# A change to a kernel

A Trainium2 kernel in Tile. Each change is traced through the code before it is run; then its result is given, and at the end why.

## The inputs

From the reference program:

~~~python
D_MODEL = 1024
BATCH = 1
SEQ = 512
DEPTH = 1
D_MIX = D_MODEL
D_CONF = D_MIX // 4
D_ATT = D_MIX // 4
D_SC = D_MIX // 4
D_POOL = D_MIX - D_CONF - D_ATT - D_SC
HEAD_DIM = 64
N_ATT_HEADS = D_ATT // HEAD_DIM
CONF_KERNEL = 31
SC_KERNEL = 3
POOL_WINDOWS = (2, 4, 8, 16)
N_POOL_GROUPS = len(POOL_WINDOWS)
POOL_GROUP_DIM = D_POOL // N_POOL_GROUPS
D_FF = 4 * D_MODEL
D_PLE = 256
Q_BLOCK = 128
EPS = 1e-6
SPLITS = (2 * D_CONF, D_ATT, D_ATT, D_ATT, N_ATT_HEADS, D_SC, D_SC, D_SC, D_POOL)
D_IN = sum(SPLITS)
SPLIT_IDX = tuple(int(s) for s in np.cumsum(SPLITS)[:-1])
HQ_A = 8
HKV_A = 2
DH_A = 64
WINDOW = 128
BLOCK_A = 128
H_B = 4
DK_B = 128
DV_B = 256
GK_RANK = 16
GATE_NORMALIZER = 16.0
CHUNK_B = 64
SUB_B = 16
D_FF_2 = 2816
CONV_W = 3
QA_W = HQ_A * DH_A
KVA_W = HKV_A * DH_A
QKB_W = H_B * DK_B
VB_W = H_B * DV_B
SPLITS_2 = (QA_W, KVA_W, KVA_W, QKB_W, QKB_W, VB_W, VB_W, GK_RANK, D_MODEL, D_MODEL)
_drawn_inputs = setup_inputs
def setup_inputs(seed=0):
    out = dict(first_inputs(seed))
    for name, value in second_inputs(seed + 1).items():
        if name != "x":
            out[name + "_2"] = value
    return out
def setup_inputs(seed=0):
    import zlib
    import numpy as np
    out = dict(_drawn_inputs(seed))
    spreads = {}
    factors = {'b_forget': 8.0,
     'conf_ln_g': 3.285,
     'conf_ln_b': 8.0,
     'pool_scale': 2.877,
     'g_ple_pre': 5.432,
     'ln_mix_g_2': 3.074,
     'q_norm_g_2': 8.0,
     'k_norm_g_2': 8.0,
     'sinks_2': 200.0,
     'b_gk_2': 7.726,
     'gla_norm_g_2': 7.176,
     'ln_ffn_g_2': 2.71,
     'conv_b_2': 8.0}
    for name, (base, spread) in spreads.items():
        noise = np.random.default_rng([zlib.crc32(name.encode()), seed]).standard_normal(out[name].shape)
        drawn = base * np.exp(spread * noise) if base else spread * noise
        out[name] = jnp.asarray(drawn.astype(out[name].dtype))
    for name, factor in factors.items():
        out[name] = (out[name] * factor).astype(out[name].dtype)
    return out
~~~

## The kernel

This version passes the check below. Parts that the changes do not touch are left out, as marked.

~~~python
from contextlib import ExitStack
import numpy as np
import concourse.bacc as bacc
import concourse.bass as bass
import concourse.tile as tile
from concourse import mybir
from concourse.bass_utils import run_bass_kernel_spmd
F32 = mybir.dt.float32
F32R = mybir.dt.float32r
BF16 = mybir.dt.bfloat16
U8 = mybir.dt.uint8
AF = mybir.ActivationFunctionType
ALU = mybir.AluOpType
AX = mybir.AxisListType
P = 128
S = 512
D = 1024
KT = D // P
NB = S // P
EPS = 1e-6
NEG = -1.0e30
CONF_KERNEL = 31
POOL_WINDOWS = (2, 4, 8, 16)
D_FF = 4096
HT = D_FF // P
D_FF_2 = 2816
HT2 = D_FF_2 // P
HCUT = (0, 11, 22, 32)
LEVELS = (64, 32, 16, 8, 4, 2, 1)
Z1 = dict(conf_a=0, conf_b=256, q=512, k=768, v=1024, f=1280, sc_h=1284, sc_b=1540, sc_c=1796, pool=2052)
Z2 = dict(qa=0, ka=512, va=640, qb=768, kb=1280, vb=1792, rb=2816, gk=3840, ga=3856, gb=4880)
_PRM = [
    ("g_mix_post", 8), ("g_mlp_pre", 8), ("g_mlp_post", 8), ("g_ple_pre", 8), ("g_ple_post", 8),
    ("g_mix_pre", 8), ("conf_dw", 2 * CONF_KERNEL), ("conf_ln_g", 2), ("conf_ln_b", 2), ("w_sc", 6),
    ("pool_scale", 2), ("b_forget", 4), ("pool_inv", 2), ("pool_cnt", 32),
    ("ln_mix_g", 8), ("gq", 1), ("gk", 1), ("sinks", 8), ("b_gk", 4), ("gla_g", 2), ("ln_ffn_g", 8),
    ("conv_w", 3 * HT2), ("conv_b", HT2),
]
PRM = {}
_o = 0
for _n, _w in _PRM:
    PRM[_n] = (_o, _w)
    _o += _w
NPRM = _o
def _range(c, n=P):
    return tuple(range(c, c + n))
def weight_plan():
    plan = []
    def chunk(name, blocks, pool=False):
        plan.append((name, blocks, pool))
    def kouter(name, tiles, ks, per=2, pool=0):
        for n, i in enumerate(range(0, len(ks), per)):
            chunk(name, [(k, c) for k in ks[i : i + per] for c in tiles], pool and n % pool == pool - 1)
    def mtile(name, c, ks, per=8, pool=False):
        for i in range(0, len(ks), per):
            chunk(name, [(k, c) for k in ks[i : i + per]], pool)
    k8 = list(range(8))
    z = Z1
    kouter("w_in", [_range(z["conf_b"]), _range(z["conf_a"]), _range(z["conf_b"] + P), _range(z["conf_a"] + P)], k8, 1)
    for i in range(2):
        chunk("w_in", [(k, _range(z["v"], 260)) for k in range(4 * i, 4 * i + 4)])
    for n in ("q", "k"):
        for t in range(2):
            mtile("w_in", _range(z[n] + t * P), k8, pool=t == 0)
    for t in range(2):
        for n in ("sc_c", "sc_h", "sc_b"):
            mtile("w_in", _range(z[n] + t * P), k8, pool=n != "sc_h")
    for t in range(2):
        mtile("w_in", _range(z["pool"] + t * P), k8, pool=t == 0)
    chunk("w_conf_pw", [(k, _range(m * P)) for m in range(2) for k in range(2)])
    kouter("w_out", [_range(m * P) for m in range(4)], [4, 5, 6, 7, 2, 3, 0, 1])
    for m in range(4, 8):
        mtile("w_out", _range(m * P), k8)
    def ple(i):
        chunk("w_ple_proj", [(k, _range(m * P)) for m in range(4 * i, 4 * i + 4) for k in range(2)])
    ple(0)
    kouter("w_up", [_range(i * P) for i in range(4)], k8, pool=2)
    for c in range(len(HCUT) - 1):
        for m in range(max(4, HCUT[c]), HCUT[c + 1]):
            mtile("w_up", _range(m * P), k8)
        for m in range(8):
            mtile("w_down", _range(m * P), list(range(HCUT[c], HCUT[c + 1])), 6)
    ple(1)
    kouter("w_ple_gate", [_range(i * P) for i in range(4)], k8, pool=2)
    for m in range(4, 8):
        mtile("w_ple_gate", _range(m * P), k8, pool=m != 5)
    z = Z2
    kouter("w_in_2", [_range(z["qa"] + j * 64, 64) + _range(z["qa"] + (4 + j) * 64, 64) for j in range(4)], k8, pool=2)
    kouter("w_in_2", [_range(z["gk"], 16) + _range(z["va"]) + _range(z["vb"], 256)], k8)
    mtile("w_in_2", _range(z["ka"]), k8)
    def head(h):
        if h:
            chunk("w_in_2", [(k, _range(z["vb"] + 256 * h, 256)) for k in range(4)])
            chunk("w_in_2", [(k, _range(z["vb"] + 256 * h, 256)) for k in range(4, 8)])
        mtile("w_in_2", _range(z["qb"] + h * P), k8)
        mtile("w_in_2", _range(z["kb"] + h * P), k8)
    def gate(h):
        for m in (2 * h, 2 * h + 1):
            mtile("w_in_2", _range(z["rb"] + m * P), k8)
    head(0)
    head(1)
    gate(0)
    gate(1)
    head(2)
    gate(2)
    head(3)
    gate(3)
    for m in range(8):
        mtile("w_in_2", _range(z["ga"] + m * P), k8)
        if m % 2 == 0:
            chunk("w_branch_a_2", [(k, _range(i * P)) for i in (m, m + 1) for k in range(4)])
    for m in range(8):
        mtile("w_in_2", _range(z["gb"] + m * P), k8)
    for m in range(8):
        mtile("w_branch_b_2", _range(m * P), k8)
    kouter("w_out_2", [_range(i * P) for i in range(4)], k8)
    for m in range(4, 8):
        mtile("w_out_2", _range(m * P), k8)
    kouter("w_ffn_in_2", [_range(0), _range(D_FF_2), _range(P), _range(D_FF_2 + P)], k8)
    for half in range(2):
        for i in range(HT2 // 2 * half, HT2 // 2 * (half + 1)):
            if i >= 2:
                mtile("w_ffn_in_2", _range(i * P), k8)
                mtile("w_ffn_in_2", _range(D_FF_2 + i * P), k8)
        for m in range(8):
            mtile("w_ffn_out_2", _range(m * P), list(range(HT2 // 2 * half, HT2 // 2 * (half + 1))), 6)
    return plan
PLAN = weight_plan()
CHUNK_COLS = [sum(len(c) for _, c in blocks) for _, blocks, _ in PLAN]
NWT = sum(CHUNK_COLS) * P
WMAX = max(CHUNK_COLS)
RAW_BUFS = 3
SPL_BUFS = 3
LOAD_AHEAD = 4
SPLIT_AHEAD = 2
class SumSq:
    def __init__(self, bd):
        self.bd, self.parts = bd, []
        self.a = None
    def add(self, src, scale=1.0, last=False, eng=None):
        bd = self.bd
        if self.a is None:
            self.a = bd.sp.tile([P, S], F32, tag="acc", name=bd.name("acc"), bufs=2)
# ... lines 144 to 146 left out
        q = bd.sp.tile([P, S], F32, tag="sq", name=bd.name("sq"), bufs=2)
# ... lines 148 to 153 left out
    def warm(self, dep):
        bd = self.bd
        w = bd.sp.tile([P, 1], F32, tag="warm", name=bd.name("warm"), bufs=1)
        bd.nc.scalar.activation(w, dep, AF.Sqrt, bias=bd.eps, scale=0.0)
class Builder:
    def __init__(self, tc, A, ctx):
        self.tc, self.nc, self.A, self.ctx = tc, tc.nc, A, ctx
        self.n = 0
        self.const = ctx.enter_context(tc.tile_pool(name="const", bufs=1))
        self.wp = ctx.enter_context(tc.tile_pool(name="wp", bufs=1))
        self.sp = ctx.enter_context(tc.tile_pool(name="sp", bufs=1))
        self.raws, self.spl = [], []
        self.wpos = 0
        self.clock, self.tasks = 0.0, []
    def name(self, s):
        self.n += 1
        return f"{s}_{self.n}"
    def load_consts(self):
        nc, A, c = self.nc, self.A, self.const
        def ld(n, shape, dt=F32):
            t = c.tile(shape, dt, name=n)
            nc.scalar.dma_start(t, A[n])
            return t
        warm = c.tile([P, 1], F32, name="warm0")
# ... lines 178 to 182 left out
        self.ones = c.tile([P, P], F32, name="ones")
        nc.vector.memset(self.ones, 1.0)
        self.eps = c.tile([P, 1], F32, name="eps")
        nc.vector.memset(self.eps, EPS)
    def load_more_consts(self):
        nc, A, c = self.nc, self.A, self.const
        def ld(n, shape, dt=F32):
            t = c.tile(shape, dt, name=n)
            nc.sync.dma_start(t, A[n])
            return t
        tmp = self.wp.tile([P, WMAX], F32, tag="raw", name="masks", bufs=RAW_BUFS)
        nc.sync.dma_start(tmp[:, :960], A["masks"])
        self.identb = c.tile([P, P], BF16, name="identb")
        nc.vector.tensor_copy(self.identb, self.ident)
        self.cmask = c.tile([P, P], BF16, name="cmask")
        nc.vector.tensor_copy(self.cmask, tmp[:, 0:128])
        self.smask = c.tile([P, 256], BF16, name="smask")
        nc.vector.tensor_copy(self.smask, tmp[:, 128:384])
        self.lmask = c.tile([P, 7 * 256 + 512], U8, name="lmask")
        for i, (o, w) in enumerate([(384 + 64 * i, 64) for i in range(7)] + [(832, 128)]):
            nc.vector.tensor_copy(
                self.lmask[:, i * 256 : i * 256 + NB * w].rearrange("p (c k) -> p c k", c=NB),
                tmp[:, o : o + w].rearrange("p (c k) -> p c k", c=1).to_broadcast([P, NB, w]),
            )
        self.wgk = ld("wgk", [16, 512])
        self.hconf = c.tile([P, 2 * CONF_KERNEL], F32, name="hconf")
        nc.vector.tensor_scalar(self.hconf, self.p("conf_dw"), 0.5, None, ALU.mult)
        self.hlg = c.tile([P, 2], F32, name="hlg")
        nc.vector.tensor_scalar(self.hlg, self.p("conf_ln_g"), 0.5, None, ALU.mult)
        self.hlb = c.tile([P, 2], F32, name="hlb")
        nc.vector.tensor_scalar(self.hlb, self.p("conf_ln_b"), 0.5, None, ALU.mult)
        self.hple = c.tile([P, 8], F32, name="hple")
        nc.vector.tensor_scalar(self.hple, self.p("g_ple_post"), 0.5, None, ALU.mult)
        self.gqk = c.tile([P, 1], F32, name="gqk")
        nc.vector.tensor_tensor(self.gqk, self.p("gq"), self.p("gk"), ALU.mult)
    def p(self, n, i=None, w=1):
        o, tot = PRM[n]
        if i is None:
            return self.prm[:, o : o + tot]
        return self.prm[:, o + i : o + i + w]
    def _dma(self, i):
        cols = CHUNK_COLS[i]
        off = sum(CHUNK_COLS[:i]) * P
        raw = self.wp.tile([P, WMAX], F32, tag="raw", name=f"raw{i}", bufs=RAW_BUFS)
        self.nc.sync.dma_start(
            raw[:, :cols], self.A["wst"][off : off + cols * P].rearrange("(p c) -> p c", p=P)
        )
        self.raws.append(raw)
    def _split(self, i):
        nc = self.nc
        cols = CHUNK_COLS[i]
        hi = self.wp.tile([P, WMAX], F32R, tag="whi", name=f"whi{i}", bufs=SPL_BUFS)
        lo = self.wp.tile([P, WMAX], F32R, tag="wlo", name=f"wlo{i}", bufs=SPL_BUFS)
        raw = self.raws[i]
        with self.tc.high_priority():
            nc.scalar.activation(hi[:, :cols], raw[:, :cols], AF.Copy)
            eng = nc.gpsimd if PLAN[i][2] else nc.vector
            eng.tensor_tensor(lo[:, :cols], raw[:, :cols], hi[:, :cols].bitcast(F32), ALU.subtract)
        self.spl.append((hi, lo))
    def prefetch(self):
        while len(self.raws) < min(len(PLAN), self.wpos + LOAD_AHEAD):
            self._dma(len(self.raws))
        while len(self.spl) < min(len(PLAN), self.wpos + SPLIT_AHEAD):
            self._split(len(self.spl))
    def nextw(self):
        i = self.wpos
        self.wpos += 1
        self.prefetch()
        while len(self.raws) <= i:
            self._dma(len(self.raws))
        while len(self.spl) <= i:
            self._split(len(self.spl))
        hi, lo = self.spl[i]
        out, c = [], 0
        for _, cols in PLAN[i][1]:
            out.append((hi[:, c : c + len(cols)], lo[:, c : c + len(cols)]))
            c += len(cols)
        return out
    def spawn(self, delay, gen):
        task = [self.clock + delay, gen]
        self.tasks.append(task)
        return task
    def tick(self, us):
        self.clock += us
        for task in list(self.tasks):
            if task[0] <= self.clock:
                self._step(task)
    def _step(self, task):
        d = next(task[1], None)
        if d is None:
            self.tasks.remove(task)
        else:
            task[0] = self.clock + d
    def finish(self, task):
        while task in self.tasks:
            self._step(task)
    def mm3(self, ps, w, x, first, last):
        mm = self.nc.tensor.matmul
        (wh, wl), (xh, xl) = w, x
        mm(ps, wl, xh, start=first, stop=False)
        mm(ps, wh, xh, start=False, stop=False)
        mm(ps, wh, xl, start=False, stop=last)
    def mm3_tok(self, ps, x, w, first, last):
        mm = self.nc.tensor.matmul
        (wh, wl), (xh, xl) = w, x
        mm(ps, xh, wl, start=first, stop=False)
        mm(ps, xh, wh, start=False, stop=False)
        mm(ps, xl, wh, start=False, stop=last)
    def mm(self, *a, **k):
        self.nc.tensor.matmul(*a, **k)
    def kouter(self, nm, xs, ks=range(8), per=2):
        pss = [self.mmps() for _ in range(nm)]
        ks = list(ks)
        mm = self.nc.tensor.matmul
        for i in range(0, len(ks), per):
            w = self.nextw()
            for a, k in enumerate(ks[i : i + per]):
                first, last = i + a == 0, i + a == len(ks) - 1
                xh, xl = xs[k]
                for m in range(nm):
                    wh, wl = w[a * nm + m]
                    mm(pss[m], wl, xh, start=first, stop=False)
                    mm(pss[m], wh, xh, start=False, stop=False)
                self.tick(nm * 0.43)
                for m in range(nm):
                    wh, wl = w[a * nm + m]
                    mm(pss[m], wh, xl, start=False, stop=last)
                self.tick(nm * 0.215)
        return pss
    def mtile(self, xs, ks=range(8), per=8):
        ps = self.mmps()
        ks = list(ks)
        for i in range(0, len(ks), per):
            w = self.nextw()
            for a, k in enumerate(ks[i : i + per]):
                self.mm3(ps, w[a], xs[k], i + a == 0, i + a == len(ks) - 1)
                self.tick(0.645)
        return ps
    def split(self, src, hi, lo, scale=None):
        nc = self.nc
        h32 = hi.bitcast(F32)
        if scale is None:
            nc.scalar.activation(hi, src, AF.Copy)
            nc.vector.tensor_tensor(lo, src, h32, ALU.subtract)
        else:
            nc.scalar.activation(hi, src, AF.Copy if isinstance(scale, float) else AF.Identity, scale=scale)
            nc.vector.scalar_tensor_tensor(lo, src, scale, h32, ALU.mult, ALU.subtract)
    def rstd_tok(self, parts, scale, sel=None, n=1, tag="rc", ptag="aux"):
# ... lines 331 to 333 left out
        for i, a in enumerate(parts):
            for b in range(NB):
                self.mm(
                    ps[:, b * n : (b + 1) * n], a[:, b * P : (b + 1) * P], sel, start=(i == 0 and b == 0),
                    stop=(i == len(parts) - 1), skip_group_check=True,
                )
        r = self.sp.tile([P, NB * n], F32, tag=tag, name=self.name(tag), bufs=3)
# ... lines 341 to 343 left out
    def bcast(self, r, ptag="aux"):
        nc = self.nc
        ps = self.aux("bc", ptag)
        dg = self.sp.tile([P, S], F32, tag="dg", name=self.name("dg"), bufs=1)
        idb = self.ident.rearrange("p (o k) -> p o k", o=1).to_broadcast([P, 2, P])
        for i in range(2):
            s = slice(i * 256, i * 256 + 256)
            rb = r[:, 2 * i : 2 * i + 2].rearrange("p (b o) -> p b o", o=1).to_broadcast([P, 2, P])
            nc.vector.tensor_tensor(dg[:, s].rearrange("p (b k) -> p b k", b=2), idb, rb, ALU.mult)
            self.mm(ps[:, s], self.ones, dg[:, s], start=True, stop=True)
        return ps
    def bcast_sb(self, r, ptag="aux"):
        ps = self.bcast(r, ptag)
        R = self.sp.tile([P, S], F32, tag="rst", name=self.name("R"), bufs=2)
        self.nc.scalar.activation(R, ps, AF.Copy)
        return R
    def rchain(self, sq, scale, ptag="aux"):
        self.rc = self.rstd_tok(sq.parts, scale, ptag=ptag)
        yield 1.2
        self.R = self.bcast_sb(self.rc, ptag)
    def sumsq(self):
        return SumSq(self)
    def pair(self, pool, tag, bufs):
        hi = pool.tile([P, S], F32R, tag=tag + "h", name=self.name(tag + "h"), bufs=bufs)
        lo = pool.tile([P, S], F32R, tag=tag + "l", name=self.name(tag + "l"), bufs=bufs)
        return hi, lo
    def psum_phase(self, ctx, name, **tags):
        self.banks = {}
        for tag, bufs in tags.items():
            pool = self.tc.tile_pool(name=name + tag, bufs=bufs, space=bass.MemoryType.PSUM, reuse_waits="tile")
            self.banks[tag] = ctx.enter_context(pool)
    def aux(self, what, tag="aux"):
        return self.banks[tag].tile([P, S], F32, tag=tag, name=self.name(what))
    def mmps(self):
        return self.aux("mm", "mm")
    def post_norm(self, sq, mg, gpost, gpre, spill=None, fill=None):
# ... lines 380 to 382 left out
        V, SC = nc.vector, nc.scalar
        E = mybir.EngineType
        with self.tc.manual_schedule(engines={E.DVE, E.Activation, E.PE}):
# ... lines 386 to 389 left out
            R = self.bcast(r)
            ev += fill
            for m in range(8):
# ... lines 393 to 395 left out
                V.tensor_tensor(self.h[m], self.h[m], mg[m], ALU.add)
                hi, lo = self.pair(self.xp, "x", 8)
                xs.append((hi, lo))
                SC.activation(hi, self.h[m], AF.Identity, scale=self.p(gpre, m))
                if m:
                    self.lo_split(m - 1, xs, gpre)
                if spill is not None:
                    nc.sync.dma_start(spill[m], self.h[m])
            self.lo_split(7, xs, gpre)
        for m in range(8):
            sq2.add(self.h[m], eng=nc.gpsimd)
        return xs, sq2
    def lo_split(self, m, xs, gpre):
        hi, lo = xs[m]
        self.nc.vector.scalar_tensor_tensor(lo, self.h[m], self.p(gpre, m), hi.bitcast(F32), ALU.mult, ALU.subtract)
    def block1_mixer(self):
        nc, A = self.nc, self.A
        V, SC = nc.vector, nc.scalar
        hip = self.tc.high_priority
        with self.tc.tile_pool(name="m1", bufs=1) as pl, ExitStack() as ctx:
            self.psum_phase(ctx, "ps1", mm=4, lg=2, pt=1, aux=1)
            def t(tag, bufs, shape=None, dt=F32):
                return pl.tile(shape or [P, S], dt, tag=tag, name=self.name(tag), bufs=bufs)
            xs = []
            sq = self.sumsq()
            for k in range(8):
                hi, lo = self.pair(self.xp, "x", 8)
                self.split(self.h[k], hi, lo, self.p("g_mix_pre", k))
                xs.append((hi, lo))
            for k in range(8):
                sq.add(self.h[k], last=(k == 7))
            rc = self.rstd_tok(sq.parts, 1.0 / D)
            R = self.bcast_sb(rc)
# ... lines 429 to 442 left out
            wpool = t("wpool", 1, [P, 256])
            nc.sync.dma_start(wpool, A["wpool"])
            one256 = t("one256", 1, [P, P])
            V.memset(one256, 1.0 / 256.0)
            w = self.nextw() + self.nextw()
            vtok = t("vtok", 1, [P, NB, 256])
            lf = t("lf", 1, [P, NB, 4])
# ... lines 450 to 467 left out
            for b in range(NB):
                self.mm(psc[:, b * P : (b + 1) * P], lfp[:, b, :], self.ucat, start=(b == 0), stop=False, skip_group_check=True)
                for b2 in range(b + 1, NB):
                    self.mm(psc[:, b2 * P : (b2 + 1) * P], lfp[:, b, :], self.ones, start=False, stop=(b2 == NB - 1 and b == NB - 2), skip_group_check=True)
            qh = [t("u", 8, [65, S]) for _ in range(4)]
            kh = [t("u", 8, [65, S]) for _ in range(4)]
# ... lines 474 to 482 left out
            for hp in range(2):
                po = self.aux("po")
                for h in (2 * hp, 2 * hp + 1):
                    pT = t("pT", 1, [P, NB, S])
                    for qb in range(NB):
                        n = (qb + 1) * P
                        lg = self.aux("lg", "lg")
                        self.mm(lg[:, :n], qh[h][:, qb * P : n], kh[h][:, :n], start=True, stop=False, skip_group_check=True)
                        self.mm(lg[:, qb * P : n], self.identb, self.cmask, start=False, stop=True, skip_group_check=True)
                        nm = t("nm", 4, [P, 4])
                        V.tensor_reduce(nm[:, 0:1], lg[:, :n], AX.X, ALU.max)
# ... lines 494 to 501 left out
                        SC.activation(
                            pT[:, : qb + 1, qb * P : n], pt[:, :n].rearrange("p (k q) -> p k q", k=qb + 1), AF.Copy
                        )
                    o = 64 * (h % 2)
                    for kb in range(NB):
                        self.mm(
                            po[o : o + 64, kb * P :], vtok[:, kb, 64 * h : 64 * h + 64], pT[:, kb, kb * P :],
                            start=(kb == 0), stop=(kb == NB - 1), skip_group_check=True,
                        )
                mix[2 + hp] = self.pair(self.xp, "x", 8)
                self.split(po, *mix[2 + hp])
            for i in range(2):
                pc = self.mtile(xs)
# ... lines 515 to 530 left out
                V.tensor_tensor(y, y, bR, ALU.mult)
                mix[4 + i] = self.pair(pl, "mix", 4)
                self.split(y, *mix[4 + i])
            for i in range(2):
                pv = self.mtile(xs)
# ... lines 536 to 561 left out
                ps = self.mmps()
                self.mm(ps, wpool[:, i * P : (i + 1) * P], d, start=True, stop=True)
                mix[6 + i] = self.pair(pl, "mix", 4)
                self.split(ps, *mix[6 + i], self.p("pool_scale", i))
            us = []
            for i in range(2):
                up = conv[i]
                u = t("cu", 2)
                V.tensor_scalar(u, up[:, 0:S], self.hconf[:, i * 31 : i * 31 + 1], None, ALU.mult)
                for j in range(1, CONF_KERNEL):
                    V.scalar_tensor_tensor(u, up[:, j : j + S], self.hconf[:, i * 31 + j : i * 31 + j + 1], u, ALU.mult, ALU.add)
                us.append(u)
            pm = self.aux("pm", "lg")
            for i in range(2):
                self.mm(pm, one256, us[i], start=(i == 0), stop=(i == 1))
            sq = self.sumsq()
            for i in range(2):
                V.tensor_tensor(us[i], us[i], pm, ALU.subtract)
                sq.add(us[i], last=(i == 1))
            Rc = self.bcast(self.rstd_tok(sq.parts, 1.0 / 256, ptag="lg"), "lg")
            ys = []
            for i in range(2):
                u = us[i]
                V.tensor_tensor(u, u, Rc, ALU.mult)
                th = t("s", 4)
                SC.activation(th, u, AF.Tanh, scale=self.hlg[:, i : i + 1], bias=self.hlb[:, i : i + 1])
                V.tensor_scalar(u, u, self.p("conf_ln_g", i), self.p("conf_ln_b", i), ALU.mult, ALU.add)
                V.scalar_tensor_tensor(th, th, 1.0, u, ALU.add, ALU.mult)
                pr = (t("u", 8, dt=F32R), t("u", 8, dt=F32R))
                self.split(th, *pr, 0.5)
                ys.append(pr)
            w = self.nextw()
            for m in range(2):
                ps = self.aux("pw", "lg")
                for k in range(2):
                    self.mm3(ps, w[2 * m + k], ys[k], k == 0, k == 1)
                mix[m] = self.pair(self.xp, "x", 8)
                self.split(ps, *mix[m])
            mg = [self.mgp.tile([P, S], F32, tag="mg", name=self.name("mg"), bufs=8) for _ in range(8)]
            sq = self.sumsq()
            def evac(m, ps):
                sq.add(ps, last=(m == 7))
                SC.activation(mg[m], ps, AF.Copy)
            pss = self.kouter(4, mix, [4, 5, 6, 7, 2, 3, 0, 1])
            for m in range(4):
                evac(m, pss[m])
            for m in range(4, 8):
                evac(m, self.mtile(mix))
        return sq, mg
    def block1_mlp(self, sq, mg, spill):
        nc, A = self.nc, self.A
        V, SC = nc.vector, nc.scalar
        hip = self.tc.high_priority
        with self.tc.tile_pool(name="f1", bufs=1, reuse_waits="tile") as pl, ExitStack() as ctx:
            self.psum_phase(ctx, "ps2", mm=6, aux=2)
            ctx.enter_context(self.tc.manual_schedule(engines={mybir.EngineType.PE}))
            def t(tag, bufs, shape=None, dt=F32):
                return pl.tile(shape or [P, S], dt, tag=tag, name=self.name(tag), bufs=bufs)
            p_ = [self.pair(pl, "p", 2) for _ in range(2)]
            for k in range(2):
                pT = t("s", 3)
                nc.sync.dma_start(pT, A["pT"][k])
                self.split(pT, *p_[k])
            pe = []
            def ple_proj():
                w = self.nextw()
                for m in range(4):
                    ps = self.mmps()
                    for k in range(2):
                        self.mm3(ps, w[2 * m + k], p_[k], k == 0, k == 1)
                    e = t("pe", 8)
                    pe.append(e)
                    yield lambda e=e, ps=ps: SC.activation(e, ps, AF.Copy)
            xs, sq = self.post_norm(sq, mg, self.p("g_mix_post"), "g_mlp_pre", fill=ple_proj)
            mg = [self.mgp.tile([P, S], F32, tag="mg", name=self.name("mg"), bufs=8) for _ in range(8)]
            def up_evac(ps):
                a = t("s", 3)
                V.scalar_tensor_tensor(a, ps, 0.0, R, ALU.max, ALU.mult)
                SC.activation(a, a, AF.Square)
                pr = self.pair(pl, "hid", HCUT[1])
                self.split(a, *pr)
                return pr
            hid = {}
            rt = self.spawn(19.0, self.rchain(sq, 1.0 / D))
            pss = self.kouter(4, xs)
            pss.append(self.mtile(xs))
            self.finish(rt)
            R = self.R
            sq = self.sumsq()
            for i, ps in enumerate(pss):
                hid[i] = up_evac(ps)
            for c in range(len(HCUT) - 1):
                ks = range(HCUT[c], HCUT[c + 1])
                for m in ks:
                    if m >= 5:
                        hid[m] = up_evac(self.mtile(xs))
                for m in range(8):
                    ps = self.mtile(hid, ks, 6)
                    if c == 0:
                        SC.activation(mg[m], ps, AF.Copy)
                    else:
                        V.tensor_tensor(mg[m], mg[m], ps, ALU.add)
                    if c == len(HCUT) - 2:
                        sq.add(mg[m], last=(m == 7))
            xs, sq = self.post_norm(sq, mg, self.p("g_mlp_post"), "g_ple_pre", fill=ple_proj)
            rt = self.spawn(19.0, self.rchain(sq, 1.0 / D))
            pss = self.kouter(4, xs)
            pss.append(self.mtile(xs))
            self.finish(rt)
            R = self.R
            sq = self.sumsq()
            def gate_evac(m, ps):
                a = t("s", 3)
                V.tensor_tensor(a, ps, R, ALU.mult)
                SC.activation(a, a, AF.Tanh, scale=0.5)
                V.scalar_tensor_tensor(pe[m], a, 1.0, pe[m], ALU.add, ALU.mult)
                sq.add(pe[m], 0.5, last=(m == 7), eng=nc.gpsimd)
            for m, ps in enumerate(pss):
                gate_evac(m, ps)
# ... lines 681 to 683 left out
    def block2_mixer(self, xs, sq, spill):
        nc, A = self.nc, self.A
        V, SC = nc.vector, nc.scalar
        hp = self.tc.high_priority
        with ExitStack() as ctx:
            pl = ctx.enter_context(self.tc.tile_pool(name="m2", bufs=1, reuse_waits="tile"))
            self.psum_phase(ctx, "ps3", mm=4, gl=2, sw=2)
            gctx = ctx.enter_context(ExitStack())
            gl = gctx.enter_context(self.tc.tile_pool(name="m2g", bufs=1, reuse_waits="tile"))
            def t(tag, dt=F32):
                return (pl if tag in "wy" else gl).tile([P, S], dt, tag=tag, name=self.name(tag), bufs=BUFS2[tag])
            def g_(tag, bufs, shape, dt=F32):
                return gl.tile(shape, dt, tag=tag, name=self.name(tag), bufs=bufs)
            def tok_group(dst, n, per):
                pss = [self.mmps()[:, :n] for _ in range(NB)]
                for i in range(0, 8, per):
                    w = self.nextw()
                    for a in range(per):
                        k = i + a
# ... lines 703 to 712 left out
            R = self.bcast_sb(rc, "gl")
# ... lines 714 to 724 left out
            for j in range(4):
# ... lines 726 to 729 left out
                for n in range(NB):
                    c = n * 8 + j * 2
                    self.mm(pr_[:, c : c + 2], sq[:, n * P : (n + 1) * P], self.bsel, start=True, stop=True)
            ps = self.mtile(xs)
            with hp():
# ... lines 735 to 737 left out
            rq = self.sp.tile([P, 32], F32, tag="rq", name="rq", bufs=1)
# ... lines 739 to 742 left out
            dg = self.sp.tile([P, S], F32, tag="dg", name=self.name("dg"), bufs=1)
            pk = self.aux("pk", "sw")
            for b in range(NB):
                s = slice(b * P, (b + 1) * P)
                for g in range(2):
                    V.tensor_scalar(dg[:, g * 256 : g * 256 + P], self.ident, rk[:, 2 * b + g : 2 * b + g + 1], None, ALU.mult)
                    self.mm(pk[64 * g : 64 * g + 64, s], self.ones[:, :64], dg[:, g * 256 : g * 256 + P], start=True, stop=True)
            V.scalar_tensor_tensor(zk, zk, self.gqk, pk, ALU.mult, ALU.mult)
            ya = [t("ya") for _ in range(4)]
            def head_in(h):
# ... lines 753 to 765 left out
                ps = self.aux("gk", "gl")
                self.mm(ps, self.wgk[:, h * P : (h + 1) * P], gkT, start=True, stop=True)
                l1 = t("gt")
                SC.activation(l1, ps, AF.Abs, bias=self.p("b_gk", h))
# ... lines 770 to 777 left out
            def gla_head(h, q, k, b, vh):
# ... lines 779 to 781 left out
                for c in range(NB):
                    s = slice(c * P, (c + 1) * P)
                    self.mm(ps[:, s], k[:, s], q[:, s], start=True, stop=True)
                V.copy_predicated(at, self.lmask[:, 7 * 256 :], ps)
                for li, B in enumerate(LEVELS):
                    nb = S // (2 * B)
                    def halves(x):
                        v = x.rearrange("p (n two b) -> p n two b", two=2, b=B)
                        return v[:, :, 0, :], v[:, :, 1, :]
                    def packed(x):
                        return x.rearrange("p (n b) -> p n b", b=B)
# ... lines 793 to 807 left out
                    for c in range(NB):
                        self.mm(ps[:, c * 64 : c * 64 + 64], kt[:, c * P : (c + 1) * P], eq[:, c * 64 : c * 64 + 64], start=True, stop=True)
                    V.copy_predicated(halves(at)[1], packed(self.lmask[:, li * 256 : li * 256 + 256]), packed(ps[:, :256]))
                qe = t("gt")
# ... lines 812 to 829 left out
                for c in range(NB - 1):
                    ps = self.aux("lv", "gl")
                    self.mm(ps[:, :256], kT[:, c * P : (c + 1) * P], vh[c], start=True, stop=True)
                    s = g_("st", 3, [P, 256])
                    if c == 0:
# ... lines 835 to 840 left out
                for e in range(2):
                    po = self.aux("po", "gl")
                    for c in range(NB):
                        s = slice(c * P, (c + 1) * P)
                        if c:
                            self.mm(po[:, s], st[c][:, e * P : (e + 1) * P], qe[:, s], start=True, stop=False)
                        self.mm(po[:, s], vh[c][:, e * P : (e + 1) * P], at[:, s], start=(c == 0), stop=True)
                    sq.add(po, last=(e == 1))
                    o = t("gt")
# ... lines 850 to 856 left out
            def head_gate(h):
                for e in range(2):
                    ps = self.mtile(xs)
                    z_, th = t("gz"), t("y")
                    with hp():
                        V.tensor_tensor(z_, ps, R, ALU.mult)
                        SC.activation(th, z_, AF.Tanh, scale=0.5)
                    V.scalar_tensor_tensor(th, th, 1.0, z_, ALU.add, ALU.mult)
                    y.append(th)
            def swa_block(n):
# ... lines 867 to 870 left out
                for jj in range(2):
# ... lines 872 to 875 left out
                    for j in range(2):
                        for g in range(2):
                            self.mm(
                                lgs[g][:, j * 256 : j * 256 + wd], zq[2 * jj + j][64 * g : 64 * g + 64, n * P : (n + 1) * P],
                                zk[64 * g : 64 * g + 64, (n + 1) * P - wd : (n + 1) * P], start=True, stop=False,
                            )
                        for g in range(2):
                            self.mm(lgs[g][:, j * 256 : j * 256 + wd], self.identb, self.smask[:, k0:], start=False, stop=True)
                    for g in range(2):
                        V.tensor_reduce(mx[:, g:4:2], lgs[g].rearrange("p (j k) -> p j k", j=2)[:, :, :wd], AX.X, ALU.max)
# ... lines 886 to 911 left out
                for g in range(2):
                    for part in parts:
                        self.mm(
                            po[64 * g : 64 * g + 64, :], vt[:, n - 1 + part, 16 + 64 * g : 16 + 64 * g + 64], pts[2 * g + part],
                            start=(part == parts[0]), stop=(part == 1), skip_group_check=True,
                        )
                for j in range(4):
                    SC.activation(ya[j][:, n * P : (n + 1) * P], po[:, j * P : (j + 1) * P], AF.Copy)
            def sig_gate():
                ps = self.mtile(xs)
                g = t("w")
                with hp():
                    V.tensor_tensor(g, ps, R, ALU.mult)
                    SC.activation(g, g, AF.Tanh, scale=0.5)
                return g
# ... lines 927 to 943 left out
            for j in range(4):
                pr = (t("w", F32R), t("w", F32R))
                self.split(ya[j], *pr)
                ya2.append(pr)
            ga = []
            for m in range(8):
                g = sig_gate()
                if m % 2 == 0:
                    w = self.nextw()
                ps = self.mmps()
                for k in range(4):
# ... lines 955 to 959 left out
            mp = ctx.enter_context(self.tc.tile_pool(name="m2m", bufs=1, reuse_waits="tile"))
            hp2 = self.ctx.enter_context(self.tc.tile_pool(name="hp2", bufs=1, side="right", reuse_waits="tile"))
            for m in range(8):
                h = hp2.tile([P, S], F32, name=f"hb{m}")
# ... lines 964 to 966 left out
            for i in range(8):
                pr = self.pair(self.xp, "x", 8) if i >= 2 else self.pair(mp, "yb", 2)
                self.split(y[i], *pr, 0.5)
                yb.append(pr)
            mr = []
            for m in range(8):
# ... lines 973 to 975 left out
                V.tensor_tensor(ga[m], ga[m], g, ALU.add)
                pr = self.pair(mp, "mr", 8)
                self.split(ga[m], *pr, 0.5)
                mr.append(pr)
            sq = self.sumsq()
            xs2 = []
            def evac(m, ps):
                V.tensor_tensor(self.h[m], self.h[m], ps, ALU.add)
                pr = self.pair(self.xp, "x", 8)
                self.split(self.h[m], *pr, self.p("ln_ffn_g", m))
                xs2.append(pr)
                sq.add(self.h[m], last=(m == 7))
# ... lines 988 to 992 left out
    def block2_ffn(self, xs, sq):
        nc, A = self.nc, self.A
        V, SC = nc.vector, nc.scalar
        with self.tc.tile_pool(name="f2", bufs=1, reuse_waits="tile") as pl, ExitStack() as ctx:
            self.psum_phase(ctx, "ps4", mm=7, aux=1)
            def t(tag, bufs, shape=None, dt=F32):
                return pl.tile(shape or [P, S], dt, tag=tag, name=self.name(tag), bufs=bufs)
            hid = []
            def evac(i, pa, pu):
# ... lines 1002 to 1008 left out
                th = t("th", 2)
                SC.activation(th, c, AF.Tanh, scale=0.5)
                V.scalar_tensor_tensor(c, th, 1.0, c, ALU.add, ALU.mult)
                V.tensor_tensor(th, pu, R, ALU.mult)
                V.tensor_tensor(c, c, th, ALU.mult)
                pr = self.pair(pl, "hid", HT2 // 2 + 1)
                self.split(c, *pr, 0.5)
                hid.append(pr)
            pss = self.kouter(4, xs)
            R = self.bcast_sb(self.rstd_tok(sq.parts, 1.0 / D))
            evac(0, pss[0], pss[1])
            evac(1, pss[2], pss[3])
            for half in range(2):
                ks = range(HT2 // 2 * half, HT2 // 2 * (half + 1))
                for i in ks:
                    if i >= 2:
                        pa = self.mtile(xs)
                        pu = self.mtile(xs)
                        evac(i, pa, pu)
                for m in range(8):
                    ps = self.mtile(hid, ks, 6)
                    V.tensor_tensor(self.h[m], self.h[m], ps, ALU.add)
                    if half:
                        nc.sync.dma_start(A["out"][m], self.h[m])
BUFS2 = dict(w=16, ya=4, qkb=8, at=2, gt=4, gz=2, y=8)
def build(tc, A):
    nc = tc.nc
    with ExitStack() as ctx:
        bd = Builder(tc, A, ctx)
        dr = ctx.enter_context(tc.tile_pool(name="dr", bufs=1, space=bass.MemoryType.DRAM))
        spill = [dr.tile([P, S], F32, name=f"spill{m}") for m in range(8)]
        bd.xp = ctx.enter_context(tc.tile_pool(name="xp", bufs=1))
        bd.load_consts()
        with tc.tile_pool(name="hp", bufs=1) as hp, tc.tile_pool(name="mgp", bufs=1) as bd.mgp:
            bd.h = []
            for k in range(8):
                h = hp.tile([P, S], F32, name=f"h{k}")
                nc.sync.dma_start(h, A["xT"][k])
                bd.h.append(h)
                bd._dma(k)
            sq, mg = bd.block1_mixer()
            xs, sq = bd.block1_mlp(sq, mg, spill)
        xs, sq = bd.block2_mixer(xs, sq, spill)
        bd.block2_ffn(xs, sq)
        assert bd.wpos == len(PLAN)
def _layout(i):
    f = np.float32
    g = {k: np.asarray(v) for k, v in i.items()}
    W = {
        "w_in": g["w_in"][0], "w_conf_pw": g["w_conf_pw"][0], "w_out": g["w_out"][0], "w_up": g["w_up"][0],
        "w_down": g["w_down"][0], "w_ple_proj": g["w_ple_proj"][0], "w_ple_gate": g["w_ple_gate"][0],
        "w_in_2": g["w_in_2"][0], "w_branch_b_2": g["w_branch_b_2"][0], "w_out_2": g["w_out_2"][0],
        "w_ffn_in_2": g["w_ffn_in_2"][0], "w_ffn_out_2": g["w_ffn_out_2"][0],
        "w_branch_a_2": g["w_branch_a_2"][0].reshape(2, 4, 64, D).transpose(1, 0, 2, 3).reshape(512, D),
    }
    wst = np.empty(NWT, f)
    o = 0
    for (name, blocks, _), cols in zip(PLAN, CHUNK_COLS):
        v = wst[o : o + P * cols].reshape(P, cols)
        c = 0
        for k, cc in blocks:
            v[:, c : c + len(cc)] = W[name][k * P : (k + 1) * P, list(cc)]
            c += len(cc)
        o += P * cols
    def tiles(x):
        x = x.reshape(-1, x.shape[-1] // P, P)
        return x.transpose(2, 1, 0).reshape(P, -1)
    def rep(x):
        return np.repeat(x.reshape(1, -1), P, 0)
    cnt = np.zeros((P, 2, 16), f)
    inv = np.zeros((P, 2), f)
    for n, w in enumerate(POOL_WINDOWS):
        r = slice(64 * (n % 2), 64 * (n % 2) + 64)
        inv[r, n // 2] = 1.0 / w
        cnt[r, n // 2] = (f(1) / np.minimum(np.arange(1, 17), w).astype(f))[None]
    prm = dict(
        g_mix_post=tiles(g["g_mix_post"]), g_mlp_pre=tiles(g["g_mlp_pre"]), g_mlp_post=tiles(g["g_mlp_post"]),
        g_ple_pre=tiles(g["g_ple_pre"]), g_ple_post=tiles(g["g_ple_post"]), g_mix_pre=tiles(g["g_mix_pre"]),
        conf_dw=tiles(g["w_conf_dw"][0]), conf_ln_g=tiles(g["conf_ln_g"]), conf_ln_b=tiles(g["conf_ln_b"]),
        w_sc=tiles(g["w_sc"][0]), pool_scale=tiles(g["pool_scale"]), b_forget=rep(g["b_forget"][0]),
        pool_inv=inv, pool_cnt=cnt.reshape(P, 32),
        ln_mix_g=tiles(g["ln_mix_g_2"]), gq=np.tile(g["q_norm_g_2"][0], 2)[:, None], gk=np.tile(g["k_norm_g_2"][0], 2)[:, None],
        sinks=rep(g["sinks_2"][0].reshape(2, 4).T), b_gk=tiles(g["b_gk_2"]), gla_g=tiles(g["gla_norm_g_2"]),
        ln_ffn_g=tiles(g["ln_ffn_g_2"]), conv_w=tiles(g["conv_w_2"][0]), conv_b=tiles(g["conv_b_2"]),
    )
    prm = np.concatenate([prm[n] for n, _ in _PRM], 1)
    q, k = np.arange(P)[:, None], np.arange(P)[None]
    half = (q // 64 == k // 64).astype(f)
    cf = np.zeros((P, 258), f)
    cf[:, 0:128] = q == k
    cf[:, 128:256] = q <= k
    cf[:, 256:258] = half[:, 0:128:64]
    mk = [np.where(k <= q, 0.0, NEG), np.where(k > q, 0.0, NEG), np.where(k <= q, 0.0, NEG)]
    for B in LEVELS:
        j = np.arange(64)[None]
        t = (j // B) * 2 * B + B + j % B
        mk.append((q // (2 * B) == t // (2 * B)) & (q % (2 * B) < B))
    mk.append(q == k)
    masks = np.concatenate(mk, 1).astype(f)
    wpool = np.zeros((P, 256), f)
    for n in range(4):
        o, c = 64 * (n % 2), P * (n // 2)
        wpool[o : o + 64, c + o : c + o + 64] = g["w_pool"][0, n]
    return dict(
        wst=wst, xT=np.ascontiguousarray(g["x"][0].T).reshape(8, P, S), prm=np.ascontiguousarray(prm, f), cf=cf, masks=masks,
        pT=np.ascontiguousarray(g["p"][0, 0].T).reshape(2, P, S),
        wpool=wpool, wgk=np.ascontiguousarray(g["w_gk_up_2"][0]),
    )
def kernel(**inputs):
    arrays = _layout(inputs)
    nc = bacc.Bacc("TRN2", target_bir_lowering=False, num_devices=1)
    A = {n: nc.dram_tensor(n, a.shape, mybir.dt.from_np(a.dtype), kind="ExternalInput").ap() for n, a in arrays.items()}
    A["out"] = nc.dram_tensor("out", (8, P, S), F32, kind="ExternalOutput").ap()
    with tile.TileContext(nc, schedule_with_timeline_sim=True) as tc:
        build(tc, A)
    r = run_bass_kernel_spmd(nc, [arrays], core_ids=[0])
    return np.ascontiguousarray(r.results[0]["out"].reshape(1, D, S).transpose(0, 2, 1))
~~~

## The check

Each version is built for the chip and then run in the instruction-level simulator with its race detector on. The run must end, and the outputs must be finite and agree with the reference within bounds. A version can fail by a data race, a semaphore race, a deadlock, NaN or inf, wrong values, a read of memory that it has not written, or a refusal by the build. The simulator fills memory that was never written with NaN and refuses most reads of bytes that still belong to an earlier tile. Tile gives a tile its slot at its first write; tiles of one tag take their slots in the order in which the code first writes them, while other ready work may be reordered; a deadlock over slots is found when the kernel is built.

## Change 1, to the kernel above

~~~diff
--- before.py
+++ after.py
@@ -72,6 +72,7 @@
     for m in range(4, 8):
         mtile("w_out", _range(m * P), k8)
     def ple(i):
+        chunk("p", [(k, _range(0, S)) for k in range(2)])
         chunk("w_ple_proj", [(k, _range(m * P)) for m in range(4 * i, 4 * i + 4) for k in range(2)])
     ple(0)
     kouter("w_up", [_range(i * P) for i in range(4)], k8, pool=2)
@@ -244,10 +245,11 @@
             self._dma(len(self.raws))
         while len(self.spl) < min(len(PLAN), self.wpos + SPLIT_AHEAD):
             self._split(len(self.spl))
-    def nextw(self):
+    def nextw(self, ahead=True):
         i = self.wpos
         self.wpos += 1
-        self.prefetch()
+        if ahead:
+            self.prefetch()
         while len(self.raws) <= i:
             self._dma(len(self.raws))
         while len(self.spl) <= i:
@@ -617,14 +619,10 @@
             ctx.enter_context(self.tc.manual_schedule(engines={mybir.EngineType.PE}))
             def t(tag, bufs, shape=None, dt=F32):
                 return pl.tile(shape or [P, S], dt, tag=tag, name=self.name(tag), bufs=bufs)
-            p_ = [self.pair(pl, "p", 2) for _ in range(2)]
-            for k in range(2):
-                pT = t("s", 3)
-                nc.sync.dma_start(pT, A["pT"][k])
-                self.split(pT, *p_[k])
             pe = []
             def ple_proj():
-                w = self.nextw()
+                p_ = self.nextw()
+                w = self.nextw(False)
                 for m in range(4):
                     ps = self.mmps()
                     for k in range(2):
@@ -1059,7 +1057,7 @@
         "w_down": g["w_down"][0], "w_ple_proj": g["w_ple_proj"][0], "w_ple_gate": g["w_ple_gate"][0],
         "w_in_2": g["w_in_2"][0], "w_branch_b_2": g["w_branch_b_2"][0], "w_out_2": g["w_out_2"][0],
         "w_ffn_in_2": g["w_ffn_in_2"][0], "w_ffn_out_2": g["w_ffn_out_2"][0],
-        "w_branch_a_2": g["w_branch_a_2"][0].reshape(2, 4, 64, D).transpose(1, 0, 2, 3).reshape(512, D),
+        "p": g["p"][0, 0].T, "w_branch_a_2": g["w_branch_a_2"][0].reshape(2, 4, 64, D).transpose(1, 0, 2, 3).reshape(512, D),
     }
     wst = np.empty(NWT, f)
     o = 0
@@ -1111,7 +1109,6 @@
         wpool[o : o + 64, c + o : c + o + 64] = g["w_pool"][0, n]
     return dict(
         wst=wst, xT=np.ascontiguousarray(g["x"][0].T).reshape(8, P, S), prm=np.ascontiguousarray(prm, f), cf=cf, masks=masks,
-        pT=np.ascontiguousarray(g["p"][0, 0].T).reshape(2, P, S),
         wpool=wpool, wgk=np.ascontiguousarray(g["w_gk_up_2"][0]),
     )
 def kernel(**inputs):
~~~

### Trace

**Step 1. The diff by hunk.**
- `ple(i)` gains `chunk("p", [(k, _range(0, S)) for k in range(2)])` ahead of the `w_ple_proj` chunk: two more plan entries of 2 × 512 = 1024 columns. `PLAN`, `CHUNK_COLS` and `NWT` change.
- `nextw` gains `ahead=True`; with `False` it skips `prefetch()`. Tags `raw`, `whi`, `wlo`, three slots each.
- `block1_mlp` loses the `p` pairs, their `s` staging tiles and the load of `A["pT"]`; `ple_proj` takes `p_ = self.nextw()` and then `w = self.nextw(False)`.
- `_layout` gains `W["p"]`.
- `_layout` drops the `pT` array.

**Step 2. Do the host bytes match the old operand?** The old array was `g["p"][0, 0].T` reshaped to (2, 128, 512), so the transposed matrix is (256, 512). The packer writes `W[name][k * P : (k + 1) * P, list(cc)]`: k=0 gives rows 0–127, columns 0–511 into chunk columns 0–511; k=1 gives rows 128–255 into columns 512–1023. `v` is `reshape(P, cols)`, and `_dma` reads with `rearrange("(p c) -> p c", p=P)`, the same partition-major order. `nextw` cuts `hi[:, 0:512]` and `hi[:, 512:1024]`, so `p_[0]` and `p_[1]` are the old k tiles. `S` is the global 512, set before `PLAN` is built.

**Step 3. Does the new chunk fit the tile?** `WMAX` is the largest chunk: the `v` chunk is 4 × 260 = 1040. The new chunk is 1024, so `WMAX` stays 1040 and the `wp` pool does not grow. `f1` only loses tiles. Nothing to sum.

**Step 4. Is the order of consumption the plan's order, with equal counts?** `ple(0)` follows `w_out` tiles 4–7 and precedes the `w_up` kouter. In the code, `evac(m, self.mtile(mix))` ends the mixer, the first `post_norm` runs `ple_proj`, then `self.kouter(4, xs)` follows. `ple(1)` follows the last `w_down` chunk and precedes `w_ple_gate`, as the second `post_norm` does. Each `ple_proj` takes two chunks, p first, as planned. Two entries added and two calls added keep `assert bd.wpos == len(PLAN)` true.

**Step 5. Are the operands legal and the numbers unchanged?** `_split` writes F32R `hi` by an ACT Copy and F32R `lo` as `raw - hi` on DVE, since the p chunk has pool False. The removed `self.split(pT, ...)` without scale did exactly that. Each matmul moves 512 columns into a [128, 512] F32 tile, one 2 KiB bank; the Trainium skill's PSUM page puts the limit at 512 output columns per matmul. Start and stop flags in `mm3` are unchanged.

**Step 6. The split slots by hand.** Let p be chunk i, proj i+1, and the next kouter's first chunks i+2, i+3, and so on.
- After chunk i-1 was consumed, `wpos` = i and splits exist through i+1.
- `p_ = self.nextw()`: `wpos` = i+1, and split i+2 is added. Its slot is that of chunk i-1, whose matmuls (last `w_out` tile, or last `w_down` part) are emitted earlier.
- `self.nextw(False)`: index i+1, `wpos` = i+2; split i+1 already exists, so both `while` loops fall through.

The three `whi`/`wlo` slots now hold p, proj and the first kouter chunk.

Would a split take p's slot before the projection matmuls are written? Split i+3 would reuse slot i. It is emitted only at the kouter's first `nextw`, after `ple_proj` has been run out: `ev += fill` sits inside `post_norm`, which returns before `kouter`. So p's last readers precede it in code order, and `ahead=False` closes this one.

**Step 7. The first kouter call.** It takes chunk i+2, with `wpos` = i+3. Splits i+3 and i+4 are emitted into the slots of p and proj. Both wait only for projection matmuls that stand earlier in PE's manual order. The kouter's first matmuls need chunk i+2, already split, so PE does not wait on these splits. At the second `nextw` (`wpos` = i+4) split i+5 takes the slot of i+2, whose eight matmul groups are already written; steady state returns.

**Step 8. The raw slots.** At p's `nextw`, `_dma(i+4)` reuses raw i+1, already split. At the kouter's first call raws grow to i+7 entries: `_dma(i+5)` reuses raw i+2, already split, but `_dma(i+6)` reuses raw i+3, and `_split(i+3)` is emitted after it. Is this a cycle? Split i+3 needs raw i+3, loaded by an earlier DMA, and a `whi` slot freed by step 7; it needs nothing from raw i+6. The sync queue is not in `engines={E.DVE, E.Activation, E.PE}` nor in the block's PE set, so the DMA may stay pending while the split is scheduled. Raws i+5 and i+6 are still first written in code order. The builder's start has the same shape: `bd._dma(k)` runs for k = 0..7 with three slots before any split. The wait is finite: split i+3 frees raw i+3, then the DMA goes.

**Step 9. Inside the manual region.** Split i+2 in `post_norm` is the kouter's chunk 0. `pool and n % pool == pool - 1` is False for n=0, so its `lo` now lies on DVE, in manual order. It reads `hi` from the ACT instruction just ahead in code order, and raw i+2, loaded long before through the slot of the already split raw i-1. All its producers and slot releases are earlier, so no loop arises between the ACT, DVE and PE orders. Several `post_norm` lines are left out; where exactly the generator is first stepped cannot be seen, but both `nextw` calls sit before its first yield, together.

**Step 10. PSUM and leftovers.** `ple_proj` still takes four of six `mm` banks and yields the same evacuation lambdas. `pT = t("s", 3)` was one user of tag `s`; the others write their own tiles before reading. No printed line still reads `A["pT"]`; the name `pT` in the mixer is a local tile. The removed DMA's waits leave with its tiles, and the new reads of `p_` are ordered behind the writes of `_split`.

**Step 11. Weighing.** The data, count, capacity and slot questions close. The riskiest new access is the reuse of p's split slot by chunk i+3; `w = self.nextw(False)` closes it by holding that split back until the projection matmuls are written. The remaining doubt is the raw DMA emitted ahead of the split that frees its slot, which step 8 finds finite. The forecast is a pass.

Verdict before the run: it passes the check (chance of passing: 88 in 100).

### Result

The version passed the check.

## Why change 1 passed

A near version deadlocked:

~~~text
DeadlockException: Deadlock detected!
Tile whi34_1745 (needed by I-1747, InstActivation from kernel.py::239) is waiting for a slot of tag 'whi' of pool 'wp' (bufs=3); all of that tag's slots are held by whi31_1651, whi32_1686, whi33_1739.
Tile raw37_1887 (needed by I-1888, InstDMACopy from kernel.py::228) is waiting for a slot of tag 'raw' of pool 'wp' (bufs=3); all of that tag's slots are held by raw34_1684, raw35_1737, raw36_1743.
If the tiles on a line above must be live at the same time, raise bufs= for their tag or give some of them another tag.
  line 1118, in kernel: with tile.TileContext(nc, schedule_with_timeline_sim=True) as tc:
~~~

From that version to this one:

~~~diff
--- before.py
+++ after.py
@@ -246,8 +246,9 @@
         while len(self.spl) < min(len(PLAN), self.wpos + SPLIT_AHEAD):
             self._split(len(self.spl))
-    def nextw(self):
+    def nextw(self, ahead=True):
         i = self.wpos
         self.wpos += 1
-        self.prefetch()
+        if ahead:
+            self.prefetch()
         while len(self.raws) <= i:
             self._dma(len(self.raws))
@@ -622,5 +623,5 @@
             def ple_proj():
                 p_ = self.nextw()
-                w = self.nextw()
+                w = self.nextw(False)
                 for m in range(4):
                     ps = self.mmps()
~~~

The place most likely to break was the pair of `nextw` calls in `ple_proj`. Counting `weight_plan`, p is chunk 31, the projection 32, and the first `w_up` chunk 33. `p_ = self.nextw()` emits split 33, so the three `whi` slots hold 31, 32 and 33.

In the near version the second `self.nextw()` also ran `prefetch()` and emitted split 34 before any projection matmul was written. That split needs the slot of chunk 31, which those matmuls still read. The message shows it: `whi34_1745`, needed by an activation, waits while `whi31_1651`, `whi32_1686`, `whi33_1739` hold all three slots. `raw37_1887` follows from it: its slot is that of raw 34, which only split 34 frees.

The loop likely closes in `post_norm`. ACT and PE are both in its manual schedule, and `R = self.bcast(r)` stands before `ev += fill`. ACT stalled at split 34 would then hold up work that PE must pass before the remaining projection matmuls. The lines that would show it are left out.

`w = self.nextw(False)` delays split 34 to the kouter, after p's last readers. The deciding rule, that a slot is not reused before the tile's readers finish, is shown by the message and the code.

On a chip. No chip run of this version is shown, and a pass in the simulator leaves that open.

The trace in hindsight. The forecast was right. Step 6 decided it: with i = 31, split i+3 is 34, which would take p's slot, and `ahead=False` holds it until after the projection. The near message names exactly these tiles. Step 8's `_dma(i+6)` is raw 37, the other tile named there; the pass settles that its wait is finite once split 34 is placed later. Steps 6 and 9 rest partly on the left-out `post_norm` lines; step 9 says so, step 6 does not.

To carry over. When an operand is moved into a prefetched weight stream and two chunks are consumed together inside a manual schedule that lists the engines of the splits and of the matmuls, count the slots of the split tags at each call, and check that no prefetch made before the first chunk's readers are written needs that chunk's slot.
